# A change to a kernel

A Trainium2 kernel in Tile for eight cores. Each change is traced through the code before it is run; then its result is given, and at the end why.

## The inputs

From the reference program:

~~~python
D_MODEL = 1024
BATCH = 1
SEQ = 256
DEPTH = 2
CONV_WIDTH = 512
CONV_HEADS = 8
CONV_HEAD_DIM = CONV_WIDTH // CONV_HEADS
CONV_K = 3
GMLP_WIDTH = 512
GMLP_HEADS = 4
GMLP_HEAD_DIM = GMLP_WIDTH // GMLP_HEADS
CHUNK = 128
MIX_WIDTH = CONV_WIDTH + GMLP_WIDTH
IN_PROJ_WIDTH = 3 * CONV_WIDTH + 2 * GMLP_WIDTH
D_FF_DENSE = 2816
N_EXPERTS = 8
TOP_K = 2
D_FF_EXPERT = 3584
N_DENSE = (DEPTH + 1) // 2
N_MOE = DEPTH // 2
ALPHA = (2 * DEPTH) ** 0.25
BETA = (8 * DEPTH) ** -0.25
LN_EPS = 1e-5
RMS_EPS = 1e-6
kernel_name = "hybrid_conv_sgu_moe_deepnorm"
_drawn_inputs = setup_float32
def setup_float32(seed: int = 0) -> dict:
    key = jax.random.key(0)
    ks = jax.random.split(key, 24)
    n = jax.random.normal
    f32 = jnp.float32
    return {
        "x": n(ks[0], (BATCH, SEQ, D_MODEL), f32),
        "w_in": n(ks[1], (DEPTH, D_MODEL, IN_PROJ_WIDTH), f32) * D_MODEL ** -0.5,
        "conv_w": n(ks[2], (DEPTH, CONV_K, CONV_WIDTH), f32) * CONV_K ** -0.5,
        "v_g": 1.0 + 0.01 * n(ks[3], (DEPTH, GMLP_WIDTH), f32),
        "v_b": 0.01 * n(ks[4], (DEPTH, GMLP_WIDTH), f32),
        "w_s": n(ks[5], (DEPTH, GMLP_HEADS, CHUNK, CHUNK), f32) * CHUNK ** -0.5,
        "b_s": 1.0 + 0.01 * n(ks[6], (DEPTH, GMLP_HEADS, CHUNK), f32),
        "out_g": 1.0 + 0.01 * n(ks[7], (DEPTH, MIX_WIDTH), f32),
        "w_out": n(ks[8], (DEPTH, MIX_WIDTH, D_MODEL), f32) * (BETA * MIX_WIDTH ** -0.5),
        "ln1_g": 1.0 + 0.01 * n(ks[9], (DEPTH, D_MODEL), f32),
        "ln1_b": 0.01 * n(ks[10], (DEPTH, D_MODEL), f32),
        "ln2_g": 1.0 + 0.01 * n(ks[11], (DEPTH, D_MODEL), f32),
        "ln2_b": 0.01 * n(ks[12], (DEPTH, D_MODEL), f32),
        "w_gate": n(ks[13], (N_DENSE, D_MODEL, D_FF_DENSE), f32) * D_MODEL ** -0.5,
        "w_up": n(ks[14], (N_DENSE, D_MODEL, D_FF_DENSE), f32) * D_MODEL ** -0.5,
        "w_down": n(ks[15], (N_DENSE, D_FF_DENSE, D_MODEL), f32) * (BETA * D_FF_DENSE ** -0.5),
        "w_router": n(ks[16], (N_MOE, D_MODEL, N_EXPERTS), f32) * D_MODEL ** -0.5,
        "we_gate": n(ks[17], (N_MOE, N_EXPERTS, D_MODEL, D_FF_EXPERT), f32) * D_MODEL ** -0.5,
        "we_up": n(ks[18], (N_MOE, N_EXPERTS, D_MODEL, D_FF_EXPERT), f32) * D_MODEL ** -0.5,
        "we_down": n(ks[19], (N_MOE, N_EXPERTS, D_FF_EXPERT, D_MODEL), f32) * (BETA * D_FF_EXPERT ** -0.5),
    }
def setup_float32(seed=0):
    import zlib
    import numpy as np
    out = dict(_drawn_inputs(seed))
    spreads = {}
    factors = {'v_g': 8.0,
     'v_b': 8.0,
     'b_s': 8.0,
     'out_g': 8.0,
     'ln1_g': 3.076,
     'ln1_b': 2.963,
     'ln2_g': 3.458,
     'ln2_b': 3.134}
    for name, (base, spread) in spreads.items():
        noise = np.random.default_rng([zlib.crc32(name.encode()), seed]).standard_normal(out[name].shape)
        drawn = base * np.exp(spread * noise) if base else spread * noise
        out[name] = __import__('jax').numpy.asarray(drawn.astype(out[name].dtype))
    for name, factor in factors.items():
        out[name] = (out[name] * factor).astype(out[name].dtype)
    return out
def setup_inputs():
    return {k: jnp.asarray(v).astype(jnp.bfloat16) for k, v in setup_float32(0).items()}
~~~

## The kernel

This version passes the check below. Parts that the changes do not touch are left out, as marked.

~~~python
import concourse.bass as bass
import concourse.tile as tile
from concourse import mybir
BF = mybir.dt.bfloat16
F32 = mybir.dt.float32
I32 = mybir.dt.int32
ALU = mybir.AluOpType
ACT = mybir.ActivationFunctionType
AX = mybir.AxisListType
G8 = [list(range(8))]
CORES = ("core_a", "core_b", "hbm")
PAIRS = ("core_a", "core_b")
# ... lines 13 to 20 left out
        "v_g": (None, PAIRS),
        "v_b": (None, PAIRS),
        "w_s": (None, PAIRS, None, None),
        "b_s": (None, PAIRS, None),
        "w_out": (None, None, CORES),
        "w_gate": (None, None, CORES),
        "w_up": (None, None, CORES),
        "w_down": (None, CORES, None),
        "we_gate": (None, PAIRS, None, "hbm"),
        "we_up": (None, PAIRS, None, "hbm"),
        "we_down": (None, PAIRS, "hbm", None),
    }
def order(tc, i, after, what):
    tc.add_manual_dep(i.ins, after.ins.name,
                      mybir.DependencyInfo(mybir.DependencyClass.NoSync, mybir.DependencyReason.DATA), reason=what)
class InOrder:
    def __init__(self, tc, engine):
        self.tc, self.engine, self.last = tc, engine, None
    def chain(self, i):
        if self.last is not None:
            order(self.tc, i, self.last, "program order")
        self.last = i
        return i
# ... lines 44 to 49 stand in the diff
        self.V = InOrder(tc, tc.nc.vector)
        self.S = InOrder(tc, tc.nc.scalar)
        self.T = InOrder(tc, tc.nc.tensor)
        self.prev = []
    def bulk(self, dst, src, window):
        i = self.tc.nc.sync.dma_start(out=dst, in_=src)
        if len(self.prev) >= window:
            self.tc.add_manual_dep(
                i.ins, self.prev[-window].ins.name,
                mybir.DependencyInfo(mybir.DependencyClass.Sync, mybir.DependencyReason.DATA),
                reason="window of weight loads")
        self.prev.append(i)
def load_small(tc, k, ins, pid):
    nc = tc.nc
    W = k.wp
    a = nc.scalar
    grp = pid // 2
    st = k.stage = W.tile([128, 128], BF, name="stage")
    k.V.memset(st[:], 0.0)
    for i, nm in enumerate(["ln1_g", "ln1_b", "ln2_g", "ln2_b"]):
        a.dma_start(out=st[i * 16:(i + 1) * 16, :], in_=ins[nm].rearrange("l (dt p) -> (l dt) p", p=128))
    a.dma_start(out=st[64:70, :], in_=ins["conv_w"].rearrange("l k n -> (l k) n"))
    a.dma_start(out=st[70:72, :], in_=ins["v_g"][:, :])
# ... lines 73 to 81 left out
def load_all(tc, k, ins, pid):
    nc = tc.nc
    W = k.wp
# ... lines 85 to 90 left out
    def mixer_w(l, groups, window):
# ... lines 92 to 94 left out
        src = ins["w_in"][l].rearrange("(kt p) (g n) -> p kt g n", p=128, n=512)
        for g in groups:
            k.bulk(w[:, :, g, :], src[:, :, g, bass.ds(grp * 128, 128)], window)
    def mixer_wo(l):
        w = W.tile([128, 8, 128], BF, name=f"wo{l}")
        k.bulk(w[:], ins["w_out"][l].rearrange("(kt p) d -> p kt d", p=128), 2)
# ... lines 101 to 103 left out
    k.wg = W.tile([128, 8, 352], BF, name="wg")
    k.wu = W.tile([128, 8, 352], BF, name="wu")
    for t, nm in ((k.wg, "w_gate"), (k.wu, "w_up")):
        src = ins[nm][0].rearrange("(kt p) f -> p kt f", p=128)
        for hf in range(2):
            k.bulk(t[:, hf * 4:hf * 4 + 4, :], src[:, hf * 4:hf * 4 + 4, :], 2)
    k.wd = W.tile([128, 3, 1024], BF, name="wd")
    for f, n in enumerate(FD):
        k.bulk(k.wd[0:n, f, :], ins["w_down"][0, f * 128:f * 128 + n], 2)
    mixer_w(1, (4, 3, 1, 2, 0), 2)
    mixer_wo(1)
    k.wr = W.tile([128, 8, 8], BF, name="wr")
    k.bulk(k.wr[:], ins["w_router"][0].rearrange("(dt p) e -> p dt e", p=128), 2)
    k.gbrow = W.tile([128, 1024], BF, name="gbrow")
    nc.gpsimd.memset(k.gbrow[:], 0.0)
    k.bulk(k.gbrow[0:1, :], ins["ln1_g"][1:2, :], 2)
    k.bulk(k.gbrow[32:33, :], ins["ln1_b"][1:2, :], 2)
def load_experts(tc, k, ins):
    gsrc = ins["we_gate"][0].rearrange("e (kt p) f -> e p kt f", p=128)
    usrc = ins["we_up"][0].rearrange("e (kt p) f -> e p kt f", p=128)
    esrc = ins["we_down"][0].rearrange("e (ft p) d -> e p ft d", p=128)
    k.eg, k.eu, k.ed = [], [], []
    def slots():
# ... lines 127 to 133 stand in the diff
            for i in range(n):
                yield t[:, i, :]
        while True:
            yield k.ep.tile([128, 2048], BF, name="ew")[:]
    free = slots()
    n = 0
    yield
    for j in range(14):
# ... lines 142 to 148 stand in the diff
    for j in range(14):
        t = next(free).rearrange("p (a d) -> p a d", a=2)
        for hf in range(2):
            k.bulk(t[:, hf, :], esrc[j // 7, :, (j % 7) * 2 + hf, :], 5)
        k.ed.append(t)
        yield
def eye(nc, k, t, n):
    k.V.memset(t[:], 1.0)
    nc.gpsimd.affine_select(out=t[:], in_=t[:], pattern=[[1, n]], compare_op=ALU.is_equal,
                            fill=0.0, base=0, channel_multiplier=-1)
def consts(tc, k):
    nc = tc.nc
    C = k.cp
    V = k.V
    k.ident = C.tile([128, 128], BF, name="ident")
    eye(nc, k, k.ident, 128)
    k.identf = C.tile([128, 128], F32, name="identf")
    V.tensor_copy(k.identf[:], k.ident[:])
    io = C.tile([128, 256], F32, name="iota")
    nc.gpsimd.iota(out=io[:], pattern=[[1, 256]], base=0, channel_multiplier=0, allow_small_or_imprecise_dtypes=True)
    k.iota = io
    k.nf = C.tile([128, 1], F32, name="nf")
    V.tensor_copy(k.nf[:], io[:, bass.ds(k.pid % 2, 1)])
# ... lines 172 to 179 left out
    for i, off in enumerate((2, -126)):
        nc.gpsimd.affine_select(out=k.idw[:, i, :], in_=k.idw[:, i, :], pattern=[[1, 130]], compare_op=ALU.is_equal,
                                fill=0.0, base=-off, channel_multiplier=-1)
# ... lines 183 to 214 left out
    ps = k.ps.tile([128, 128], BF, name="bank")
# ... lines 216 to 253 left out
def start_x(tc, k):
    nc = tc.nc
    xg = k.act.tile([128, 8, 1, 258], BF, name="xg0")
    nc.gpsimd.memset(xg[:, :, :, 0:2], 0.0)
    for n in range(2):
        ps = k.ps.tile([128, 8, 128], BF, name="bank")
        for dt in range(8):
            k.T.transpose(ps[:, dt, :], k.x_tm[:, n, dt * 128:(dt + 1) * 128], k.ident[:])
        dst = xg[:, :, 0, 2 + n * 128:2 + (n + 1) * 128]
        k.V.tensor_copy(dst, ps[:])
    k.xg = xg
    k.xs = k.act.tile([128, 256], F32, name="xs")
    k.V.tensor_copy(k.xs[:], xg[:, bass.ds(k.pid, 1), 0, 2:258].rearrange("p o t -> p (o t)"))
def rank2_rows(tc, k, lhs_gb, w_of, n, name):
    ps = k.ps.tile([33, n], F32, name="bank")
# ... lines 269 to 271 left out
    k.S.copy(t[:], ps[:])
# ... lines 273 to 275 left out
    ps = k.ps.tile([128, 6, 33], F32, name="bank")
# ... lines 277 to 284 left out
    k.V.tensor_scalar(out=k.nc_f[:], in0=ps[:, :, 0], scalar1=-1.0, scalar2=None, op0=ALU.mult)
    k.V.tensor_copy(k.e_f[:], ps[:, :, 32])
def rep_rows(tc, k, row, n, name):
    nc = tc.nc
    ps = k.ps.tile([128, 2, n], F32, name="bank")
    for i in range(2):
        k.T.matmul(ps[:, i, :], lhsT=k.sel2[:, i, :], rhs=row[:], start=True, stop=True)
    t = k.cp.tile([128, 2, n], F32, name=name)
    k.V.tensor_copy(t[:], ps[:])
    return t
def pre_rows(tc, k):
    w = k.win[1]
    k.ce_p = rank2_rows(tc, k, k.gb[1, 0], lambda kt: w[:, kt, 0:4, :].rearrange("p g n -> p (g n)"), 512, "ce_p")
    k.ce_v = rank2_rows(tc, k, k.gb[1, 0], lambda kt: w[:, kt, 4, :], 128, "ce_v")
    k.ce_r = rank2_rows(tc, k, k.gb[0, 1], lambda kt: k.wr[:, kt, :], 8, "ce_r")
def pre_rep(tc, k):
    V = k.V
    k.ceV = rep_rows(tc, k, k.ce_v, 128, "ceV")
    k.ceB = rep_rows(tc, k, k.ce_r, 8, "ceB")
    k.lnwr = k.cp.tile([128, 9], F32, name="lnwr")
    V.tensor_copy(k.lnwr[:, 0:1], k.lnw[:])
    V.tensor_scalar(out=k.lnwr[:, 1:9], in0=k.wr[:, bass.ds(k.pid, 1), :].rearrange("p o e -> p (o e)"),
                    scalar1=own_g(k, 0, 1), scalar2=None, op0=ALU.mult)
def mixer(tc, k, l, cc, sems, gap=lambda: None):
# ... lines 309 to 314 stand in the diff
    first = l == 0
    s_v, s_c, s_s = sems
    n0 = k.n0
    def proj(ps, g, width):
        off = n0 if width == 130 else n0 + 2
        i = 0
        for a in range(hl):
            for kt in range(8):
                mm(ps, lhsT=w[:, kt, g, :], rhs=xg[:, kt, a, bass.ds(off, width)], start=i == 0 and g in (3, 1),
                   stop=first and i == 8 * hl - 1, skip_group_check=True)
                i += 1
    pv = k.ps.tile([128, 128], F32, name="bank")
    i = 0
    for a in range(hl):
# ... lines 329 to 335 stand in the diff
    else:
        token_stats(tc, k, False)
# ... lines 338 to 362 stand in the diff
        V.reduce_sum(out=tot[:], in_=sta[:].rearrange("p (h n) f -> p n f h", n=2)[:, bass.ds(k.n, 1), :, :]
                     .rearrange("p o f h -> p (o f) h"), axis=AX.X)
        mu = A.tile([128, 1], F32, name="vmu")
        V.tensor_scalar(out=mu[:], in0=tot[:, 0:1], scalar1=1.0 / 512, scalar2=None, op0=ALU.mult)
        nv = A.tile([128, 1], F32, name="vnv")
        V.scalar_tensor_tensor(out=nv[:], in0=tot[:, 0:1], scalar=mu[:], in1=tot[:, 1:2], op0=ALU.mult, op1=ALU.subtract)
# ... lines 369 to 375 stand in the diff
        V.tensor_scalar(out=t0[:], in0=hp[:, 0:128], scalar1=k.par[:, cw:cw + 1], scalar2=None, op0=ALU.mult)
        for j in (1, 2):
            V.scalar_tensor_tensor(out=t0[:], in0=hp[:, j:j + 128], scalar=k.par[:, cw + j:cw + j + 1],
                                   in1=t0[:], op0=ALU.mult, op1=ALU.add)
    if first:
        params(tc, k)
        proj(pu[:, 0, :], 3, 128)
        k.S.activation(u[:], pu[:, 0, :], ACT.Gelu)
# ... lines 384 to 390 stand in the diff
        V.tensor_mul(hp[:], c_sb[:], pch[:, 1, :])
        conv_taps()
        proj(pu[:, 1, :], 0, 128)
        V.tensor_mul(y[:, 0, :], pu[:, 1, :], t0[:])
    else:
        proj(pu[:, 0, :], 3, 128)
        proj(pch[:, 0, :], 1, 130)
        proj(pch[:, 1, :], 2, 130)
        dg = A.tile([128, 3, 130], F32, name="dgw")
        V.tensor_mul(dg[:], k.idw[:, 0, :].unsqueeze(1).broadcast_to([128, 3, 130]),
                     own[:, 0:3].unsqueeze(2).broadcast_to([128, 3, 130]))
        V.tensor_mul(dg[:, :, 0:2], k.idw[:, 1, 0:2].unsqueeze(1).broadcast_to([128, 3, 2]),
                     own[:, 3:6].unsqueeze(2).broadcast_to([128, 3, 2]))
# ... lines 404 to 419 stand in the diff
        rank2(pch[:, 1, :], 2, 130)
        proj(pu[:, 1, :], 0, 128)
# ... lines 422 to 442 stand in the diff
           skip_group_check=True)
        k.S.activation(rr[:, i, :], pss[:, i, :], ACT.Ln, bias=k.eps_rms[:])
        k.S.activation(rr[:, i, :], rr[:, i, :], ACT.Exp, scale=-0.5)
    def share(i, sem):
        yn = A.tile([128, 2, 128], BF, name=f"yn{i}")
        V.scalar_tensor_tensor(out=yf[:, i, :], in0=y[:, i, :], scalar=k.par[:, 72 + 2 * l + i:73 + 2 * l + i],
                               in1=rr[:, i, :], op0=ALU.mult, op1=ALU.mult)
        V.tensor_copy(yn[:, 0, :], yf[:, i, :])
        V.tensor_sub(yn[:, 1, :], yf[:, i, :], yn[:, 0, :])
        ya = k.d[f"ya{i}"]
        inc = cc.remote_dma_broadcast_einops(ya[:], yn[:], remote_sem=sem, repeat="R p h t -> S p R h t")
# ... lines 454 to 460 stand in the diff
    rms(1)
    ys = share(1, s_s)
    pm = k.ps.tile([128, 256], F32, name="bank")
    def contract(i, ya):
        v = ya[:].rearrange("p (j n) h t -> p j h n t", n=2)
        for j in range(4):
            for a in range(2):
                mm(pm[:].rearrange("p (n t) -> p n t", n=2), lhsT=k.wo[l][:, i * 4 + j, :], rhs=v[:, j, a],
                   start=i == 0 and j == 0 and a == 0, stop=i == 1 and j == 3 and a == 1)
    gap()
    contract(0, yc)
    contract(1, ys)
    return pm
def send_z(tc, k, pm, a, l, route=False):
    nc = tc.nc
    A = k.act
    V = k.V
    if route:
        xg = A.tile([128, 8, 256], BF, name="xg")
        dst, pat, w = xg[:], "R p t -> S p R t", 10
    else:
        xg = A.tile([128, 8, 2, 258], BF, name="xg")
        nc.gpsimd.memset(xg[:, :, :, 0:2], 0.0)
        dst, pat, w = xg[:, :, :, 2:258], "R p h t -> S p R h t", 2
    sta = A.tile([128, 8, 2 * w], F32, name=f"zsta{w}")
    with tc.collective(replica_groups=G8, shared_outs=[dst, sta[:]], sems=2) as cc:
        s_z, s_t = cc.sems
        z = A.tile([128, 256], F32, name="zown")
        V.scalar_tensor_tensor(out=z[:], in0=k.xs[:], scalar=ALPHA, in1=pm, op0=ALU.mult, op1=ALU.add)
# ... lines 490 to 497 left out
        inc = cc.remote_dma_broadcast_einops(dst, mine[:, 0, :] if route else mine[:], remote_sem=s_z, repeat=pat)
        cc.wait_inc(s_z, inc, acquire=[dst])
        k.xg = xg
# ... lines 501 to 509 left out
        inc = cc.remote_dma_broadcast_einops(sta[:], st[:], remote_sem=s_t, repeat="R p f -> S p R f")
        cc.wait_inc(s_t, inc, acquire=[sta[:]])
# ... lines 512 to 514 left out
    A = k.act
    V = k.V
    half = A.tile([128, n], I32, name=f"nr_h{n}")
    V.tensor_scalar(out=half[:], in0=var[:].bitcast(I32), scalar1=1, scalar2=None, op0=ALU.arith_shift_right)
    g = A.tile([128, n], I32, name=f"nr_g{n}")
    V.tensor_scalar(out=g[:], in0=half[:], scalar1=-1.0, scalar2=float(0x5F3759DF), op0=ALU.mult, op1=ALU.add)
# ... lines 521 to 524 left out
        V.scalar_tensor_tensor(out=t[:], in0=t[:], scalar=-0.5, in1=var[:], op0=ALU.mult, op1=ALU.mult)
        V.scalar_tensor_tensor(out=out[:], in0=t[:], scalar=1.5, in1=y, op0=ALU.add, op1=ALU.mult)
        y = out[:]
def token_stats(tc, k, on_act):
    nc = tc.nc
    A = k.act
    V = k.V
    w = k.zsta.shape[2] // 2
    tot = A.tile([128, 2, w], F32, name=f"ztot{w}")
    V.reduce_sum(out=tot[:].rearrange("p n i -> p (n i)"), in_=k.zsta[:].rearrange("p r f -> p f r"), axis=AX.X)
# ... lines 535 to 537 left out
    V.tensor_scalar(out=k.nmu[:], in0=k.mu, scalar1=-1.0, scalar2=None, op0=ALU.mult)
# ... lines 539 to 541 left out
    V.scalar_tensor_tensor(out=var[:], in0=tot[:, :, w - 1], scalar=LN_EPS, in1=m2[:], op0=ALU.add, op1=ALU.subtract)
# ... lines 543 to 555 left out
        k.V.tensor_scalar(out=dg[:, n, :], in0=k.identf[:], scalar1=what[:, n:n + 1], scalar2=None, op0=ALU.mult)
    ps = k.ps.tile([128, 256], F32, name="bank")
    k.T.matmul(ps[:], lhsT=k.onesf[:], rhs=dg[:].rearrange("p n t -> p (n t)"), start=True, stop=True)
    return ps
def ln_rows(tc, k):
    A = k.act
    V = k.V
# ... lines 563 to 565 left out
    k.S.copy(k.mu_rep[:], pmu[:])
    pr = replicate(tc, k, k.rs, "rs")
    k.S.copy(k.rs_rep[:], pr[:])
def own_slice(tc, k, a, l):
    nc = tc.nc
    A = k.act
    V = k.V
# ... lines 573 to 576 left out
    V.tensor_scalar(out=xs[:], in0=t[:], scalar1=own_g(k, a, l), scalar2=own_b(k, a, l), op0=ALU.mult, op1=ALU.add)
    k.xs = xs
def dense_ffn(tc, k):
    nc = tc.nc
    A = k.act
    V = k.V
    mm = k.T.matmul
    hs = []
    tmp = A.tile([128, 4096], BF, name="ffn")
# ... lines 586 to 588 left out
    def gate_up(f):
        n = FD[f]
        pg = k.ps.tile([128, 2, 256], F32, name="bank")
        for a, w in ((0, k.wg), (1, k.wu)):
            for i in range(16):
                mm(pg[0:n, a, :], lhsT=w[:, i % 8, f * 128:f * 128 + n], rhs=k.xg[:, i % 8, i // 8, 2:258],
                   start=i == 0, stop=i == 15)
        return pg
    def hidden(f, pg):
        n = FD[f]
        t, sg, hf = t_f, sg_f, hf_f
# ... lines 600 to 605 left out
        V.scalar_tensor_tensor(out=hf[0:n, :], in0=t[0:n, 1, :], scalar=k.e_f[0:n, f * 2 + 1:f * 2 + 2], in1=sg[0:n, :],
                               op0=ALU.add, op1=ALU.mult)
        h = tmp[:, 2048 + f * 512:2560 + f * 512].rearrange("p (a t) -> p a t", a=2)
        k.S.copy(h[0:n, 0, :], hf[0:n, :])
        V.tensor_sub(h[0:n, 1, :], hf[0:n, :], h[0:n, 0, :])
# ... lines 611 to 621 left out
    send = A.tile([128, 2, 8, 128], F32, name="fsend")
    recv = A.tile([128, 2, 8, 128], F32, name="frecv")
    pm = A.tile([128, 256], F32, name="pm")
    def down(f, half):
        n = FD[f]
        cols = slice(0, 256) if half is None else slice(half * 128, half * 128 + 128)
        for dt in range(8):
            for a in range(2):
                mm(k.acc[dt // 2][:, dt % 2, cols], lhsT=k.wd[0:n, f, dt * 128:(dt + 1) * 128], rhs=hs[f][0:n, a, cols],
                   start=f == 0 and a == 0 and dt % 2 == 0, stop=f == 2 and a == 1, skip_group_check=True)
    with tc.collective(replica_groups=G8, shared_outs=[recv[:]], sems=2) as cc:
        down(0, None)
        down(1, None)
        for half in range(2):
            down(2, half)
            for j in range(4):
                dst = send[:, half, 2 * j:2 * j + 2, :]
                src = k.acc[j][:, :, half * 128:half * 128 + 128]
                if j % 2 == 0:
                    V.tensor_copy(dst, src)
                else:
                    k.S.copy(dst, src)
            inc = cc.remote_dma_broadcast_einops(recv[:, half], send[:, half].rearrange("p s t -> p (s t)"),
                                                 remote_sem=cc.sems[half], rearrange="R p (S f) -> S p R f")
            cc.wait_inc(cc.sems[half], inc, acquire=[recv[:, half]])
# ... lines 647 to 649 left out
        V.reduce_sum(out=pm[:, half * 128:half * 128 + 128], in_=recv[:, half].rearrange("p r t -> p t r"), axis=AX.X)
    return pm
def route(tc, k):
    nc = tc.nc
    A = k.act
    V = k.V
    mm = k.T.matmul
    pgs = k.pgs = [k.ps.tile([128, 2, 256], F32, name="bank") for j in range(4)]
    for t in pgs:
        mm(t[:].rearrange("p a c -> p (a c)"), lhsT=k.onesb[0:1, :], rhs=k.zero[:], start=True, stop=True)
    zt = []
    for n in range(2):
        for hf in range(2):
            ps = k.acc[n * 2 + hf][:].rearrange("p a c -> p (a c)")
            for dt in range(4):
                mm(ps[:, dt * 128:(dt + 1) * 128], lhsT=k.xg[:, hf * 4 + dt, n * 128:(n + 1) * 128], rhs=k.ident[:],
# ... lines 666 to 671 left out
    mx = A.tile([128, 2, 8], F32, name="mx")
    ix = A.tile([128, 2, 8], mybir.dt.uint32, name="ix")
    for n in range(2):
        V.scalar_tensor_tensor(out=lg[:, n, :], in0=k.ceB[:, 0, :], scalar=k.nmu[:, n:n + 1], in1=k.tot[:, n, 1:9],
                               op0=ALU.mult, op1=ALU.add)
    for n in range(2):
        V.scalar_tensor_tensor(out=lg[:, n, :], in0=lg[:, n, :], scalar=k.rs[:, n:n + 1], in1=k.ceB[:, 1, :],
                               op0=ALU.mult, op1=ALU.add)
    pst = pgs[0][0:33, 0, :].rearrange("p (n t) -> p n t", n=2)
    for n in range(2):
        mm(pst[:, n, :], lhsT=k.stg[:, n, :], rhs=k.identf[:], start=True, stop=True, skip_group_check=True)
    k.S.copy(k.rows2[0:33], pst)
    for n in range(2):
        for hf in range(2):
            mm(zt[n * 2 + hf], lhsT=k.rows2[:, n, :], rhs=k.gbrow[:, hf * 512:(hf + 1) * 512], start=False, stop=True,
               skip_group_check=True)
    late = A.tile([128, 2, 2048], BF, name="fsend")
    ztm = late[:, 0].rearrange("p (n d) -> p n d", n=2)
    for n in range(2):
        for hf in range(2):
            k.S.activation(ztm[:, n, hf * 512:(hf + 1) * 512], zt[n * 2 + hf], ACT.Identity, scale=k.rs[:, n:n + 1])
    k.S.preload_act_table(ACT.Silu)
    for n in range(2):
        V.max(out=mx[:, n, :], in_=lg[:, n, :])
    for n in range(2):
        V.max_index(out=ix[:, n, :], in_max=mx[:, n, :], in_values=lg[:, n, :])
    m = A.tile([128, 2, 2, 2], F32, name="selm")
    for e in range(2):
        V.tensor_scalar(out=m[:, :, :, e], in0=ix[:, :, 0:2], scalar1=k.pidf[:, e:e + 1], scalar2=None, op0=ALU.is_equal)
    selb = A.tile([128, 2, 2], BF, name="selb")
    V.tensor_add(selb[:], m[:, :, 0, :], m[:, :, 1, :])
    sel = A.tile([128, 2, 2], F32, name="sel")
    V.tensor_add(sel[:], m[:, :, 0, :], m[:, :, 1, :])
    pp = pgs[1][:, 0, 0:6].rearrange("p (i e) -> p i e", e=2)
    mm(pp[:, 2, :], lhsT=k.onesb[:], rhs=selb[:, 0, :], start=True, stop=False, skip_group_check=True)
    mm(pp[:, 2, :], lhsT=k.onesb[:], rhs=selb[:, 1, :], start=False, stop=True, skip_group_check=True)
    mm(pp[:, 0, :], lhsT=k.tri[:], rhs=selb[:, 0, :], start=True, stop=True, skip_group_check=True)
    mm(pp[:, 1, :], lhsT=k.tri[:], rhs=selb[:, 1, :], start=True, stop=False, skip_group_check=True)
    mm(pp[:, 1, :], lhsT=k.onesb[:], rhs=selb[:, 0, :], start=False, stop=True, skip_group_check=True)
    cnt = A.tile([1, 2], I32, name="cnt")
    V.tensor_scalar(out=cnt[:], in0=pp[0:1, 2, :], scalar1=1.0, scalar2=None, op0=ALU.max)
    pos = A.tile([128, 2, 2], F32, name="pos")
    V.tensor_copy(pos[:], pp[:, 0:2, :])
    G = A.tile([128, 2, 2, 256], BF, name="G")
    def onehot(e):
        for n in range(2):
            V.tensor_scalar(out=G[:, e, n, :], in0=k.iota[:], scalar1=pos[:, n, e:e + 1], scalar2=sel[:, n, e:e + 1],
                            op0=ALU.is_equal, op1=ALU.mult)
    onehot(0)
    (ld,), cns = nc.values_load_multi_w_load_instructions(cnt[0:1, 0:2], engines=[mybir.EngineType.PE], min_val=1, max_val=256)
    k.T.chain(ld)
    regs = []
    for e in range(2):
        regs.append(nc.tensor.shape_register(e))
        k.T.move_shape([regs[e]], [[(1, cns[e])]])
    def mmn(e, out, lhsT, rhs, **kw):
        k.T.matmul(out.shape_from_register(regs[e]), lhsT=lhsT, rhs=rhs.shape_from_register(regs[e]), **kw)
    k.mmn = mmn
    k.xe = [late[:, 1].rearrange("p (dt c) -> p dt c", dt=8)]
    def gather(e, banks):
        for j in range(4):
            ps = banks[j]
            for i in range(2):
                dt = j * 2 + i
                for n in range(2):
                    mmn(e, ps[:, i, :], ztm[:, n, dt * 128:(dt + 1) * 128], G[:, e, n, :], start=i == 0 and n == 0, stop=n == 1,
                        skip_group_check=True)
            if j % 2 == 0:
                V.tensor_copy(k.xe[e][:, j * 2:j * 2 + 2, :], ps[:])
            else:
# ... lines 742 to 749 stand in the diff
    d = A.tile([128, 2], F32, name="rd")
    V.tensor_sub(d[:], k.mx[:, :, 0], k.mx[:, :, 1])
    th = A.tile([128, 2], F32, name="rth")
    k.S.activation(th[:], d[:], ACT.Tanh, scale=0.5)
    sg = A.tile([128, 2, 2], F32, name="rsg")
    V.tensor_sub(sg[:], k.m[:, :, 0, :], k.m[:, :, 1, :])
    V.tensor_mul(sg[:], sg[:], th[:].unsqueeze(2).broadcast_to([128, 2, 2]))
    V.tensor_add(sg[:], sg[:], k.sel[:])
    gate = A.tile([128, 2, 2], F32, name="gate")
    V.tensor_scalar(out=gate[:], in0=sg[:], scalar1=0.5, scalar2=None, op0=ALU.mult)
    for e in range(2):
        for n in range(2):
            V.tensor_scalar(out=k.G[:, e, n, :], in0=k.G[:, e, n, :], scalar1=gate[:, n, e:e + 1], scalar2=None, op0=ALU.mult)
def spill_sizes(tc, k):
    nc = tc.nc
    V = k.V
    big = k.act.tile([1, 2], I32, name="big")
    V.tensor_tensor(out=big[:, 0:1], in0=k.cnt[:, 0:1], in1=k.cnt[:, 1:2], op=ALU.max)
# ... lines 768 to 782 stand in the diff
        for c in range(2):
            for n in range(2):
                k.T.transpose(k.ps_scat[:, e, c, n, :], k.G[:, e, n, c * 128:(c + 1) * 128], k.ident[:])
def scatter_copy(tc, k):
    k.scat = k.act.tile([128, 2, 2, 2, 128], BF, name="S")
    k.V.tensor_copy(k.scat[:], k.ps_scat)
def moe(tc, k, mid):
    A = k.act
    V = k.V
    hbuf = []
    for name, shape, n in (("wg", [128, 11, 256], 11), ("wu", [128, 11, 256], 11), ("wd", [128, 12, 256], 6)):
        t = k.wp.tile(shape, BF, name=name)
        hbuf += [t[:, i, :] for i in range(n)]
    for i in range(2 * FT):
        e, pg = i // FT, k.pgs[i % 4]
        for a, w in ((0, k.eg), (1, k.eu)):
            for kt in range(8):
                k.mmn(e, pg[:, a, :], w[i // 2][:, kt, (i % 2) * 128:(i % 2) * 128 + 128], k.xe[e][:, kt, :],
                      start=kt == 0, stop=kt == 7)
        sg = A.tile([128, 256], F32, name="esg", bufs=2)
        k.S.activation(sg[:], pg[:, 0, :], ACT.Silu)
        V.tensor_mul(hbuf[i], sg[:], pg[:, 1, :])
        if i in mid:
            mid[i]()
    k.S.preload_act_table_set(LNEXP)
    return hbuf
def moe_down(tc, k, hbuf, at):
    k.acc8 = k.acc + k.pgs
    def one(i, q, j):
        w = k.ed[i // 2][:, i % 2, :].rearrange("p (d q) -> p q d", q=4)
        e = i // FT
        k.mmn(e, k.acc8[q * 2 + j][:, e, :], w[:, q, j * 128:(j + 1) * 128], hbuf[i], start=i == 0, stop=i % FT == FT - 1,
              skip_group_check=True)
    for i in range(2 * FT - LASTF):
# ... lines 817 to 819 left out
    for q in range(4):
        for i in range(LASTF):
            at(q, i * 2)
            for j in range(2):
                one(2 * FT - LASTF + i, q, j)
def own_diag(tc, k):
    k.dgo = [k.act.tile([128, 2, 128], F32, name="dg_" + nm) for nm in ("mu", "rs")]
    for i, c in enumerate((own_g(k, 0, 1), own_b(k, 0, 1), own_g(k, 1, 1), own_b(k, 1, 1))):
        k.V.tensor_scalar(out=k.dgo[i // 2][:, i % 2, :], in0=k.identf[:], scalar1=c, scalar2=None, op0=ALU.mult)
def own_mm(tc, k):
    for i in range(2):
        k.T.matmul(k.acc[1][:, i, :], lhsT=k.onesf[:], rhs=k.dgo[i][:].rearrange("p a b -> p (a b)"), start=i == 0, stop=True,
                   skip_group_check=True)
    k.p2 = k.acc[1][:].rearrange("p a (b c) -> p (a b) c", b=2)
    k.ps_x = k.acc[2][:, 0, :].rearrange("p (n t) -> p n t", n=2)
    for n in range(2):
        k.T.transpose(k.ps_x[:, n, :], k.z[:, n * 128:(n + 1) * 128], k.identf[:])
def own_tm(tc, k):
    A = k.act
    V = k.V
    k.gbo = A.tile([128, 4, 128], F32, name="gbo")
    k.S.copy(k.gbo[:], k.p2)
    x = k.xtm = A.tile([128, 2, 128], F32, name="xtm")
    ars = A.tile([128, 2], F32, name="ars")
    V.tensor_scalar(out=ars[:], in0=k.rs[:], scalar1=ALPHA, scalar2=None, op0=ALU.mult)
    for n in range(2):
        V.tensor_scalar(out=x[:, n, :], in0=k.ps_x[:, n, :], scalar1=k.mu[:, n:n + 1], scalar2=ars[:, n:n + 1],
                        op0=ALU.subtract, op1=ALU.mult)
    V.tensor_mul(x[:], x[:], k.gbo[:, 0, :].unsqueeze(1).broadcast_to([128, 2, 128]))
# ... lines 849 to 861 stand in the diff
        for e in range(2):
            ps = k.acc8[q * 2 + c][:, e, :]
            for j in range(2):
                src = k.yT[:, q * 2 + j, e, c * 128:(c + 1) * 128]
                dst, idn = ps[:, j * 128:(j + 1) * 128], k.ident[:]
                if c:
                    dst, idn = dst.shape_from_register(k.r128), idn.shape_from_register(k.r128)
                k.T.matmul(dst, lhsT=src, rhs=idn, start=e == 0 and j == 0, stop=True, skip_group_check=True)
    V.tensor_copy(k.ytm[:, 0, 0, q, :], k.acc8[q * 2][:, 0, :])
    k.S.copy(k.ytm[:, 1, 0, q, :], k.acc8[q * 2][:, 1, :])
    for e in range(2):
        k.S.activation(k.ytm[:, e, 1, q, :].shape_from_register(k.a256), k.acc8[q * 2 + 1][:, e, :].shape_from_register(k.a256),
                       ACT.Copy)
def tail_send(tc, k, q, cc):
    ps = k.acc8[q * 2]
    for n in range(2):
        for c in range(2):
            for e in range(2):
                dst, src = ps[:, n, :], k.ytm[:, e, c, q, :]
                if c:
                    dst, src = dst.shape_from_register(k.r256), src.shape_from_register(k.r256)
                k.T.matmul(dst, lhsT=k.scat[:, e, c, n, :], rhs=src, start=n == 0 and c == 0 and e == 0, stop=c == 1 and e == 1,
                           skip_group_check=True)
    for n in range(2):
        dst = k.send2[:, q, :, n, :]
        src = ps[:, n, :].rearrange("p (r d) -> p r d", r=8)
        if n == 0:
            k.V.tensor_copy(dst, src)
        else:
            k.S.copy(dst, src)
    recv = k.trecv[:, q]
    inc = cc.remote_dma_broadcast_einops(recv, k.send2[:, q].rearrange("p r n d -> p (r n d)"), remote_sem=cc.sems[q],
                                         rearrange="R p (S f) -> S p R f")
    cc.wait_inc(cc.sems[q], inc, acquire=[recv])
def tail_sum(tc, k, q):
    ps = k.acc8[q * 2 + 1][:, 0, 0:64].rearrange("p (n d) -> p n d", n=2)
    for r in range(8):
        k.T.matmul(ps.rearrange("p n d -> p (n d)"), lhsT=k.ident[:], rhs=k.trecv[:, q, r], start=r == 0, stop=r == 7)
    h = slice(q, 128, 4)
    k.V.tensor_add(k.zt[:, :, h], k.xtm[:, :, h], ps)
    for n in range(2):
        k.S.activation(k.zt2[:, n, h], k.zt[:, n, h], ACT.Square, accum_out=k.fst[:, q * 4 + 2 + n:q * 4 + 3 + n])
    k.V.reduce_sum(out=k.fst[:, q * 4:q * 4 + 2], in_=k.zt[:, :, h], axis=AX.X)
def finish(tc, k, out, down):
# ... lines 906 to 911 stand in the diff
    k.zt = A.tile([128, 2, 128], F32, name="zown")
    k.zt2 = A.tile([128, 2, 128], F32, name="z2")
# ... lines 914 to 929 stand in the diff
            tail_sum(tc, k, q)
        inc = cc.remote_dma_broadcast_einops(sta[:], st[:], remote_sem=cc.sems[4], repeat="R p f -> S p R f")
        cc.wait_inc(cc.sems[4], inc, acquire=[sta[:]])
        z = k.zt
        V.tensor_mul(z[:], z[:], k.gbo[:, 2, :].unsqueeze(1).broadcast_to([128, 2, 128]))
        tot = A.tile([128, 4], F32, name="ftot")
        V.reduce_sum(out=tot[:], in_=sta[:].rearrange("p r (q f) -> p f (r q)", q=4), axis=AX.X)
        m2 = A.tile([128, 2], F32, name="fm2")
        V.scalar_tensor_tensor(out=m2[:], in0=tot[:, 0:2], scalar=2.0 ** -20, in1=tot[:, 0:2], op0=ALU.mult, op1=ALU.mult)
        mu = A.tile([128, 2], F32, name="fmu")
        V.tensor_scalar(out=mu[:], in0=tot[:, 0:2], scalar1=-1.0 / 1024, scalar2=None, op0=ALU.mult)
        rs = A.tile([128, 2], F32, name="frs")
        V.scalar_tensor_tensor(out=rs[:], in0=tot[:, 2:4], scalar=1.0 / 1024, in1=m2[:], op0=ALU.mult, op1=ALU.subtract)
        k.S.activation(rs[:], rs[:], ACT.Ln, bias=k.eps_ln[:])
        k.S.activation(rs[:], rs[:], ACT.Exp, scale=-0.5)
        for n in range(2):
            V.scalar_tensor_tensor(out=z[:, n, :], in0=k.gbo[:, 2, :], scalar=mu[:, n:n + 1], in1=z[:, n, :],
                                   op0=ALU.mult, op1=ALU.add)
        for n in range(2):
            ob = A.tile([128, 128], BF, name=f"ob{n}")
            V.scalar_tensor_tensor(out=ob[:], in0=z[:, n, :], scalar=rs[:, n:n + 1], in1=k.gbo[:, 3, :],
                                   op0=ALU.mult, op1=ALU.add)
            inc = cc.remote_dma_broadcast_einops(allo[:, n], ob[:], remote_sem=cc.sems[5 + n], repeat="R p d -> S p R d")
            cc.wait_inc(cc.sems[5 + n], inc, acquire=[allo[:, n]])
    for n, q in ((0, nc.sync), (1, nc.scalar)):
        q.dma_start(out=out[0, n * 128:(n + 1) * 128, :], in_=allo[:, n].rearrange("p r d -> p (r d)"))
def mix_block(tc, k, l, gap):
    A = k.act
# ... lines 958 to 960 left out
    with tc.collective(replica_groups=G8, shared_outs=[t[:] for t in d.values()], sems=3) as cc:
        pm = mixer(tc, k, l, cc, cc.sems, gap)
    return pm
def kernel(tc, ins, outs):
# ... lines 965 to 968 left out
    k.n0 = (pid % 2) * 128
    with (
        tc.sbuf_pool(name="wp", bufs=1) as k.wp,
        tc.sbuf_pool(name="cp", bufs=1) as k.cp,
        tc.sbuf_pool(name="act", bufs=1) as k.act,
        tc.sbuf_pool(name="ep", bufs=EP) as k.ep,
        tc.psum_pool(name="pacc", bufs=1) as pacc,
        tc.psum_pool(name="ps", bufs=4) as k.ps,
    ):
        k.acc = [pacc.tile([128, 2, 256], F32, name=f"acc{j}") for j in range(4)]
        load_small(tc, k, ins, pid)
        load_all(tc, k, ins, pid)
        k.S.preload_act_table(ACT.Gelu)
        consts(tc, k)
        start_x(tc, k)
        loads = load_experts(tc, k, ins)
        def load(n):
            for _ in range(n):
                next(loads)
        load(EP + 1)
        pm = mix_block(tc, k, 0, lambda: None)
        load(4)
        send_z(tc, k, pm[:], 0, 0)
        pre_ffn(tc, k)
        pm = dense_ffn(tc, k)
        load(4)
        send_z(tc, k, pm[:], 1, 0)
        pre_rep(tc, k)
        def gap():
            own_slice(tc, k, 1, 0)
        pm = mix_block(tc, k, 1, gap)
        load(4)
        send_z(tc, k, pm[:], 0, 1, True)
# ... lines 1002 to 1013 stand in the diff
~~~

## The check

Each version is built for the chip and then run in the instruction-level simulator with its race detector on. The run must end, and the outputs must be finite and agree with the reference within bounds. A version can fail by a data race, a semaphore race, a deadlock, NaN or inf, wrong values, a read of memory that it has not written, or a refusal by the build. The simulator fills memory that was never written with NaN and refuses most reads of bytes that still belong to an earlier tile. Tile gives a tile its slot at its first write; tiles of one tag take their slots in the order in which the code first writes them, while other ready work may be reordered; a deadlock over slots is found when the kernel is built.

## Change 1, to the kernel above

~~~diff
--- before.py
+++ after.py
@@ -44,6 +44,16 @@
     def __getattr__(self, name):
         f = getattr(self.engine, name)
         return lambda *a, **kw: self.chain(f(*a, **kw))
+class Arena:
+    def __init__(self, t):
+        self.t, self.off = t[:].rearrange("p a b -> p (a b)"), 0
+    def f32(self, *shape):
+        n = 1
+        for d in shape:
+            n *= d
+        v = self.t[:, self.off:self.off + 2 * n].bitcast(F32)
+        self.off += 2 * n
+        return v if len(shape) == 1 else v.rearrange("p (a b) -> p a b", a=shape[0])
 class K:
     def __init__(self, tc):
         self.tc = tc
@@ -127,7 +137,7 @@
         for _ in range(EP):
             yield k.ep.tile([128, 2048], BF, name="ew")[:]
         for pool, name, n in ((k.wp, "win0", 2), (k.wp, "x_tm", 1), (k.act, "xg0", 1), (k.act, "ffn", 2), (k.act, "frecv", 2),
-                              (k.wp, "win1", 2), (k.act, "ya0", 1), (k.act, "ya1", 1), (k.act, "xg", 1)):
+                              (k.wp, "win1", 2), (k.act, "ya0", 1), (k.act, "ya1", 1), (k.act, "arena", 3), (k.act, "xg", 1)):
             t = pool.tile([128, 2 if name == "xg" else n, 2048], BF, name=name)
             if name == "xg":
                 k.xe.append(t[:, 1, :].rearrange("p (dt c) -> p dt c", dt=8))
@@ -142,7 +152,7 @@
         for lst, src in ((k.eg, gsrc), (k.eu, usrc)):
             t = next(free).rearrange("p (kt f) -> p kt f", kt=8)
             for hf in range(4):
-                k.bulk(t[:, hf * 2:(hf + 1) * 2, :], src[j // 7, :, hf * 2:(hf + 1) * 2, (j % 7) * 256:(j % 7 + 1) * 256], 5 if n < EP + 8 else 8)
+                k.bulk(t[:, hf * 2:(hf + 1) * 2, :], src[j // 7, :, hf * 2:(hf + 1) * 2, (j % 7) * 256:(j % 7 + 1) * 256], 4 if n < 30 else 8)
             lst.append(t)
             n += 1
             yield
@@ -309,6 +319,7 @@
     nc = tc.nc
     A = k.act
     V = k.V
+    k.ar = Arena(A.tile([128, 3, 2048], BF, name="arena"))
     xg, w = k.xg, k.win[l]
     hl = xg.shape[2]
     mm = k.T.matmul
@@ -329,7 +340,7 @@
         for kt in range(8):
             mm(pv[:], lhsT=xg[:, kt, a, bass.ds(n0 + 2, 128)], rhs=w[:, kt, 4, :], start=i == 0, stop=i == 8 * hl - 1)
             i += 1
-    gv = A.tile([128, 128], F32, name="gv")
+    gv = k.ar.f32(128)
     st = A.tile([128, 2], F32, name="vst")
     if first:
         gin = pv[:]
@@ -338,25 +349,25 @@
         own = A.tile([128, 6], F32, name="own_s")
         for i, what in ((0, k.nmu), (2, k.rs), (1, k.sd)):
             V.tensor_copy(own[:, i:i + 1], what[:, bass.ds(k.n, 1)])
-        gt = A.tile([128, 128], F32, name="gt")
+        gt = k.ar.f32(128)
         V.scalar_tensor_tensor(out=gt[:], in0=k.ceV[:, 0, :], scalar=own[:, 0:1], in1=pv[:], op0=ALU.mult, op1=ALU.add)
         V.scalar_tensor_tensor(out=gt[:], in0=gt[:], scalar=own[:, 2:3], in1=k.ceV[:, 1, :], op0=ALU.mult, op1=ALU.add)
         for i, what in enumerate((k.nmu, k.sd, k.rs)):
             V.tensor_mul(own[:, 3 + i:4 + i], what[:, 0:1], k.nf[:])
         gin = gt[:]
     k.S.activation(gv[:], gin, ACT.Gelu, accum_out=st[:, 0:1])
-    gv2 = A.tile([128, 128], F32, name="gv2")
+    gv2 = k.ar.f32(128)
     k.S.activation(gv2[:], gv[:], ACT.Square, accum_out=st[:, 1:2])
     sta = k.d["vsta"]
     inc = cc.remote_dma_broadcast_einops(sta[:], st[:], remote_sem=s_v, repeat="R p f -> S p R f")
     cc.wait_inc(s_v, inc, acquire=[sta[:]])
     pu = k.ps.tile([128, 2, 128], F32, name="bank")
     pch = k.ps.tile([128, 2, 130], F32, name="bank")
-    u = A.tile([128, 128], F32, name="u")
-    y = A.tile([128, 2, 128], F32, name="y")
-    hp = A.tile([128, 130], F32, name="hp")
+    u = k.ar.f32(128)
+    y = k.ar.f32(2, 128)
+    hp = k.ar.f32(130)
     cw = 64 + l * 3
-    t0 = A.tile([128, 128], F32, name="cv")
+    t0 = k.ar.f32(128)
     pz = k.ps.tile([128, 128], F32, name="bank")
     def v_norm():
         tot = A.tile([128, 2], F32, name="vtot")
@@ -369,7 +380,7 @@
         V.tensor_scalar(out=nv[:], in0=nv[:], scalar1=-1.0 / 512, scalar2=LN_EPS, op0=ALU.mult, op1=ALU.add)
         rs = A.tile([128, 1], F32, name="vrs")
         rsqrt(tc, k, nv, rs, 1)
-        vn = A.tile([128, 128], F32, name="vn")
+        vn = k.ar.f32(128)
         V.tensor_scalar(out=vn[:], in0=gv[:], scalar1=mu[:], scalar2=rs[:], op0=ALU.subtract, op1=ALU.mult)
         mm(pz[:], lhsT=vn[:], rhs=k.wct[:, l, :], start=True, stop=True)
     def conv_taps():
@@ -384,7 +395,7 @@
         k.S.preload_act_table_set(LNEXP)
         params2(tc, k)
         proj(pch[:, 0, :], 1, 130)
-        c_sb = A.tile([128, 130], F32, name="c_sb")
+        c_sb = k.ar.f32(130)
         V.tensor_copy(c_sb[:], pch[:, 0, :])
         proj(pch[:, 1, :], 2, 130)
         v_norm()
@@ -404,16 +415,16 @@
         prow = k.acc[0][0:33, 0, 0:130]
         mm(prow, lhsT=k.sel33[:, 0, :], rhs=dg[:, 0, :], start=True, stop=False)
         mm(prow, lhsT=k.sel33[:, 1, :], rhs=dg[:, 1, :], start=False, stop=True)
-        rows = A.tile([33, 130], F32, name="rows")
-        V.tensor_copy(rows[:], prow)
+        rows = k.ar.f32(130)
+        V.tensor_copy(rows[0:33, :], prow)
         prw = k.acc[1][:, 0, 0:130]
         mm(prw, lhsT=k.onesf[:], rhs=dg[:, 2, :], start=True, stop=True)
-        rw = A.tile([128, 130], F32, name="rw")
-        rw2 = A.tile([128, 130], F32, name="rw2")
+        rw = k.ar.f32(130)
+        rw2 = k.ar.f32(130)
         V.tensor_copy(rw[:], prw)
         k.S.activation(rw2[:], prw, ACT.Square)
         def rank2(ps, g, width):
-            mm(ps, lhsT=k.ce_p[:, g * 128:(g + 1) * 128], rhs=rows[:, 130 - width:130], start=False, stop=True,
+            mm(ps, lhsT=k.ce_p[:, g * 128:(g + 1) * 128], rhs=rows[0:33, 130 - width:130], start=False, stop=True,
                skip_group_check=True)
         rank2(pu[:, 0, :], 3, 128)
         rank2(pch[:, 0, :], 1, 130)
@@ -422,21 +433,21 @@
         rank2(pu[:, 1, :], 0, 128)
         v_norm()
         ln_rows(tc, k)
-        ut = A.tile([128, 128], F32, name="ut")
+        ut = k.ar.f32(128)
         V.tensor_mul(ut[:], pu[:, 0, :], rw[:, 2:130])
         k.S.activation(u[:], ut[:], ACT.Gelu)
         k.S.preload_act_table_set(LNEXP)
-        c_sb = A.tile([128, 130], F32, name="c_sb")
+        c_sb = k.ar.f32(130)
         V.tensor_mul(c_sb[:], pch[:, 0, :], rw2[:])
         V.tensor_mul(hp[:], c_sb[:], pch[:, 1, :])
         conv_taps()
-        b_sb = A.tile([128, 128], F32, name="b_sb")
+        b_sb = k.ar.f32(128)
         V.tensor_mul(b_sb[:], pu[:, 1, :], rw[:, 2:130])
         V.tensor_mul(y[:, 0, :], b_sb[:], t0[:])
-    y2 = A.tile([128, 2, 128], F32, name="y2")
+    y2 = k.ar.f32(2, 128)
     pss = k.ps.tile([128, 2, 128], F32, name="bank")
-    rr = A.tile([128, 2, 128], F32, name="rr")
-    yf = A.tile([128, 2, 128], F32, name="yf")
+    rr = k.ar.f32(2, 128)
+    yf = k.ar.f32(2, 128)
     def rms(i):
         V.tensor_mul(y2[:, i, :], y[:, i, :], y[:, i, :])
         mm(pss[:, i, :], lhsT=(k.rms_c if i == 0 else k.rms_s)[:], rhs=y2[:, i, :], start=True, stop=True,
@@ -454,7 +465,7 @@
         cc.wait_inc(sem, inc, acquire=[ya[:]])
         return ya
     rms(0)
-    zz = A.tile([128, 128], F32, name="z")
+    zz = k.ar.f32(128)
     V.scalar_tensor_tensor(out=zz[:], in0=pz[:], scalar=k.par[:, 70 + l:71 + l], in1=k.zb[l][:], op0=ALU.mult, op1=ALU.add)
     V.tensor_mul(y[:, 1, :], zz[:], u[:])
     yc = share(0, s_c)
@@ -742,8 +753,10 @@
                 k.S.copy(k.xe[e][:, j * 2:j * 2 + 2, :], ps[:])
     gather(0, pgs)
     onehot(1)
+    k.cnt = cnt
+    spill_sizes(tc, k)
     k.gather1 = lambda: gather(1, k.acc)
-    k.G, k.cnt, k.mx, k.m, k.sel = G, cnt, mx, m, sel
+    k.G, k.mx, k.m, k.sel = G, mx, m, sel
 def scatter_gates(tc, k):
     A = k.act
     V = k.V
@@ -768,15 +781,21 @@
     V.tensor_scalar(out=big[:, 0:1], in0=big[:, 0:1], scalar1=128.5, scalar2=None, op0=ALU.is_gt)
     V.tensor_scalar(out=big[:, 1:2], in0=big[:, 0:1], scalar1=255.0, scalar2=1.0, op0=ALU.mult, op1=ALU.add)
     V.tensor_scalar(out=big[:, 0:1], in0=big[:, 0:1], scalar1=127.0, scalar2=1.0, op0=ALU.mult, op1=ALU.add)
+    k.big = big
+def spill_regs(tc, k):
+    nc = tc.nc
+    big = k.big
     (ld,), (n1, n2) = nc.values_load_multi_w_load_instructions(big[0:1, 0:2], engines=[mybir.EngineType.PE], min_val=1, max_val=256)
     k.T.chain(ld)
     k.r128, k.r256 = nc.tensor.shape_register(2), nc.tensor.shape_register(3)
     k.T.move_shape([k.r128], [[(1, n1)]])
     k.T.move_shape([k.r256], [[(1, n2)]])
-    (ld,), (_, n3) = nc.values_load_multi_w_load_instructions(big[0:1, 0:2], engines=[mybir.EngineType.Activation], min_val=1, max_val=256)
+    (ld,), (n0, n3) = nc.values_load_multi_w_load_instructions(big[0:1, 0:2], engines=[mybir.EngineType.Activation], min_val=1, max_val=256)
     k.S.chain(ld)
     k.a256 = nc.scalar.shape_register(0)
     k.S.move_shape([k.a256], [[(1, n3)]])
+    k.a128 = nc.scalar.shape_register(1)
+    k.S.move_shape([k.a128], [[(256, 2), (1, n0)]])
 def scatter_matrix(tc, k):
     k.ps_scat = k.acc[0][:].rearrange("p a c -> p (a c)").bitcast(BF).rearrange("p (e c n t) -> p e c n t", e=2, c=2, n=2)
     for e in range(2):
@@ -849,13 +868,11 @@
     V.scalar_tensor_tensor(out=x[:], in0=k.gbo[:, 1, :].unsqueeze(1).broadcast_to([128, 2, 128]), scalar=ALPHA, in1=x[:],
                            op0=ALU.mult, op1=ALU.add)
 def tail_copy(tc, k, q):
-    if q == 0:
-        k.yT = k.act.tile([128, 8, 2, 256], BF, name="frecv")
-        k.ytm = k.act.tile([128, 2, 2, 4, 256], BF, name="ffn")
-        k.send2 = k.act.tile([128, 4, 8, 2, 32], BF, name="send2")
-        tc.nc.gpsimd.memset(k.ytm[:, :, 1], 0.0)
-    k.V.tensor_copy(k.yT[:, q * 2], k.acc8[q * 2][:])
-    k.S.copy(k.yT[:, q * 2 + 1], k.acc8[q * 2 + 1][:])
+    k.V.tensor_copy(k.yT[:, q * 2, :, 0:128], k.acc8[q * 2][:, :, 0:128])
+    k.S.copy(k.yT[:, q * 2 + 1, :, 0:128], k.acc8[q * 2 + 1][:, :, 0:128])
+    for j in range(2):
+        k.S.activation(k.yT[:, q * 2 + j, :, 128:256].shape_from_register(k.a128),
+                       k.acc8[q * 2 + j][:, :, 128:256].shape_from_register(k.a128), ACT.Copy)
 def tail_turn(tc, k, q):
     V = k.V
     for c in range(2):
@@ -906,6 +923,11 @@
     nc = tc.nc
     A = k.act
     V = k.V
+    k.yT = A.tile([128, 8, 2, 256], BF, name="frecv")
+    k.ytm = A.tile([128, 2, 2, 4, 256], BF, name="ffn")
+    nc.gpsimd.memset(k.yT[:, :, :, 128:256], 0.0)
+    nc.gpsimd.memset(k.ytm[:, :, 1], 0.0)
+    k.send2 = A.tile([128, 2, 4, 8, 2, 32], BF, name="fsend")[:, 0]
     k.trecv = A.tile([128, 4, 8, 64], BF, name="ya1")
     sta = A.tile([128, 8, 16], F32, name="fsta")
     allo = A.tile([128, 2, 8, 128], BF, name="ya0")
@@ -914,16 +936,15 @@
     st = k.fst = A.tile([128, 16], F32, name="fst")
     with tc.collective(replica_groups=G8, shared_outs=[k.trecv[:], sta[:], allo[:]], sems=7) as cc:
         def at(q, i):
-            if q == 0:
-                return
-            if i == 0:
+            if q > 0 and i == 0:
                 tail_copy(tc, k, q - 1)
-            if i == 8:
+            if q > 0 and i == 18:
                 tail_turn(tc, k, q - 1)
-            if i == 16:
-                tail_send(tc, k, q - 1, cc)
+            if q > 1 and i == 6:
+                tail_send(tc, k, q - 2, cc)
         down(at)
         tail_copy(tc, k, 3)
+        tail_send(tc, k, 2, cc)
         tail_turn(tc, k, 3)
         tail_send(tc, k, 3, cc)
         for q in range(4):
@@ -1002,12 +1023,9 @@
         route(tc, k)
         for _ in loads:
             pass
-        def mids():
-            scatter_gates(tc, k)
-            spill_sizes(tc, k)
-        hbuf = moe(tc, k, {3: k.gather1, 9: mids, 15: lambda: scatter_matrix(tc, k), 17: lambda: scatter_copy(tc, k),
+        hbuf = moe(tc, k, {3: k.gather1, 7: lambda: scatter_gates(tc, k), 12: lambda: spill_regs(tc, k), 15: lambda: scatter_matrix(tc, k), 17: lambda: scatter_copy(tc, k),
                            18: lambda: own_diag(tc, k), 20: lambda: own_mm(tc, k), 23: lambda: own_tm(tc, k)})
         finish(tc, k, outs[0], lambda at: moe_down(tc, k, hbuf, at))
 LNEXP = "natural_log_exp_and_others"
-EP = 14
-LASTF = 10
+EP = 15
+LASTF = 14
~~~

### Trace

**Step 1. The hunks.**
- `Arena`: hands out F32 views of one BF tile.
- `load_experts`: tag "arena" gives three slots before "xg"; the gate/up window is 4.
- `mixer`: act tiles (`gv`, `gt`, `gv2`, `u`, `y`, `hp`, `t0`, `vn`, `c_sb`, `rows`, `rw`, `rw2`, `ut`, `b_sb`, `y2`, `rr`, `yf`, `zz`) become arena views.
- `route`: calls `spill_sizes`. A new `spill_regs` holds the register loads and adds `k.a128`.
- `tail_copy`: columns 0:128 are copied statically, 128:256 under `a128`.
- `finish`: allocates `yT` (frecv), `ytm` (ffn) and `send2` (fsend), with two memsets; `at` has new times.
- Mids move; EP goes from 14 to 15, LASTF from 10 to 14.

**Step 2. Does the arena hold all views?** The larger case is l=1. Nine views have 128 elements (gv, gt, gv2, u, t0, vn, ut, b_sb, zz): 1152. Four have 256 (y, y2, rr, yf): 1024. Five have 130 (hp, rows, rw, rw2, c_sb): 650. The sum is 2826 F32, and `self.off += 2 * n` ends at 5652 of 3*2048 = 6144. `self.off` counts BF elements and advances by `2 * n`, so each start is a multiple of 4 bytes, as the Trainium skill's SBUF page asks of fp32. The views do not overlap.

**Step 3. Is any view read before it is written, or outside its written part?** `rows` is now 128 partitions high but written only by `V.tensor_copy(rows[0:33, :], prow)`; its reader is `rhs=rows[0:33, 130-width:130]`. `gv` is written by the Gelu before Square and `v_norm`. `y` halves are written before `rms(0)` and `rms(1)` respectively; the rr halves come from the Ln. No uncovered byte is read.

**Step 4. Arena lifetime.** Three tiles carry the tag with one slot: mixer 0, mixer 1, the experts. Each is first written in code order. Mixer 0's views are last read by `share(1, s_s)`; the `yn` tiles that are sent are not arena views. Mixer 1 begins two phases later. Which load call reaches the expert arena? `load(EP + 1)` spends one `next` on the opening `yield`, so it fills n=0..14. Three `load(4)` calls reach n=26. The slots are win0 15,16; x_tm 17; xg0 18; ffn 19,20; frecv 21,22; win1 23,24; ya0 25; ya1 26. So arena 27..29 and xg 30 come in `for _ in loads`, after `route`. Mixer 1 is long past, so no write needs a later release.

**Step 5. `k.xe` and the xg tile.** `k.xe.append` runs when the generator reaches "xg", after `k.xe = [late...]` in `route`. Index 1 is therefore in place for `gather1` at mid 3. The weight half of that tile is now n=30, i.e. `ed[2]`, viewed `(a d)` with a=2; `xe[1]` is the other half. The slot waits on route's reads of the old `xg`, all earlier in code.

**Step 6. Do the expert loads deadlock?** There are 28 + 14 = 42 loads; 31 slots precede reuse, so 11 go to second-round "ew". Those take first-round slots n=0..10, holding `eg[0..5]` and `eu[0..4]`, which moe reads up to i=11. None of those moe steps needs an `ed`. No third round occurs. The window is `4 if n < 30`, and n stays under 28 in that loop, so it is always 4; each wait is on an earlier DMA of the same list, so no cycle forms.

**Step 7. Space.** Growth is 12288 (arena) + 4096 (one ew). Removed are 11304 bytes of tiles plus send2's 4*8*2*32*2 = 4096. The net is about 1 KiB before padding. The total cannot be formed from printed lines, so this stays a small risk.

**Step 8. `spill_sizes` early, `spill_regs` at 12.** `k.cnt = cnt` stands before the call. `big[:, 1:2]` is computed from the 0/1 flag before `big[:, 0:1]` is overwritten, giving (1,1) or (128,256). `k.big` is read at i=12; `r128`, `r256`, `a256`, `a128` are first used in the tail, which follows. `scatter_gates` at 7 rewrites `k.G` in place; its raw readers are `gather(0)` in route and `gather1` at 3, both earlier. `scatter_matrix` at 15 reads the gated values.

**Step 9. `a128` shape.** `[[(256, 2), (1, n0)]]` must fit both operands. `yT[:, q*2+j, :, 128:256]` has e step 256 and t step 1. `acc8[...][:, :, 128:256]` of a [128,2,256] tile has the same element steps. With n0=128 all is copied; with n0=1 one column per expert.

**Step 10. What fills the rest of yT?** `nc.gpsimd.memset(k.yT[:, :, :, 128:256], 0.0)` covers all q and both e, in SBUF, legal for GpSimd. With n0=1, columns 129..255 are zero; column 128 may be a stale PSUM value, as are columns past the count below 128. Are they finite? The banks held gate/up sums, gathers, `route`'s earlier results (the zero fill and the `zt` sums among them), `own_mm`'s results and the BF scatter bits of gates between 0 and 1, all finite as F32. Their scatter rows are zero because `G` is one-hot. `ytm[:, :, 1]` has its own memset, and `tail_send` reads its c=1 columns under `r256`.

**Step 11. PSUM in `tail_copy`.** Vector reads `acc8[q*2]` and Scalar now reads the same bank. The PSUM page calls two readers in one bank × quadrant a collision. Tile serializes two engines on one bank of a tensor, so these reads follow each other. Then `tail_turn` overwrites that bank only after both, through the tracked tile.

**Step 12. Tail schedule.** `at(q, i * 2)` passes 0..26, so 0, 6 and 18 occur. q=1: copy 0, turn 0. q=2: copy 1, send 0, turn 1. q=3: copy 2, send 1, turn 2. Then copy 3, send 2, turn 3, send 3. Each q is copied, turned and sent once in that order, and `cc.sems[q]` sees one increment and one wait. `down` for q touches only banks 2q and 2q+1.

**Step 13. LASTF=14.** The first loop covers i=0..13, all of e=0; lines 817-819 are left out. The q loop covers i=14..27, all e=1. `start=i == 0` clears the bank's bits, so i=14 finds clear bits in the e=1 half and overwrites there, as the PSUM page states.

**Step 14. Reused tags in `finish`.** frecv and ffn experts (`eu[9]`..`eg[11]`) are last read at moe i=23. fsend's `late` holds `ztm` and `xe[0]`, read until i=13. `send2` is 8192 bytes, equal to the tag's size; only its first half is written and read. ya0 and ya1 hold `eu[12]` and `eg[13]`, finished at i=27. All precede `finish` in code.

**Step 15. Weighing.** No fault was met. The riskiest new access is the two-dimensional register shape on the Scalar copy into `yT`; it is closed by matching steps in `[[(256, 2), (1, n0)]]` and by the `yT` memset for columns it leaves. The remaining doubt is space and register-shape handling that no printed line shows. The forecast is that this version passes.

Verdict before the run: it passes the check (chance of passing: 80 in 100).

### Result

The version passed the check.

## Why change 1 passed

A near version read memory that it had not written, or went out of bounds:

~~~text
concourse.bass_interp.WorkerFailure: Worker process crashed during simulation: 1 (exit code 1), 2 (exit code 1), 3 (exit code 1), 4 (exit code 1), 5 (exit code 1), 6 (exit code 1), 7 (exit code 1), 8 (exit code 1)
Worker 1 raised RuntimeError: Attempt to read data for sbuf tensor frecv_2167 (id: 242) accessed memory that's potentially conflicting with
- frecv_870 (line 141, id: 113)
~~~

From that version to this one:

~~~diff
--- before.py
+++ after.py
@@ -869,9 +869,4 @@
                            op0=ALU.mult, op1=ALU.add)
 def tail_copy(tc, k, q):
-    if q == 0:
-        k.yT = k.act.tile([128, 8, 2, 256], BF, name="frecv")
-        k.ytm = k.act.tile([128, 2, 2, 4, 256], BF, name="ffn")
-        k.send2 = k.act.tile([128, 2, 4, 8, 2, 32], BF, name="fsend")[:, 0]
-        tc.nc.gpsimd.memset(k.ytm[:, :, 1], 0.0)
     k.V.tensor_copy(k.yT[:, q * 2, :, 0:128], k.acc8[q * 2][:, :, 0:128])
     k.S.copy(k.yT[:, q * 2 + 1, :, 0:128], k.acc8[q * 2 + 1][:, :, 0:128])
@@ -929,4 +924,9 @@
     A = k.act
     V = k.V
+    k.yT = A.tile([128, 8, 2, 256], BF, name="frecv")
+    k.ytm = A.tile([128, 2, 2, 4, 256], BF, name="ffn")
+    nc.gpsimd.memset(k.yT[:, :, :, 128:256], 0.0)
+    nc.gpsimd.memset(k.ytm[:, :, 1], 0.0)
+    k.send2 = A.tile([128, 2, 4, 8, 2, 32], BF, name="fsend")[:, 0]
     k.trecv = A.tile([128, 4, 8, 64], BF, name="ya1")
     sta = A.tile([128, 8, 16], F32, name="fsta")
~~~

The easiest place to break is the second half of `yT`. `tail_copy` writes columns 128:256 only under `a128`; with `n0` = 1 that is one column per expert. `tail_turn` for c=1 nevertheless takes the whole block as weights: `src = k.yT[:, q * 2 + j, e, c * 128:(c + 1) * 128]`, since only `dst` and `idn` are shortened by `r128`. Columns 129 to 255 are therefore read whatever the counts are. The line that keeps this right is `nc.gpsimd.memset(k.yT[:, :, :, 128:256], 0.0)`.

The near version cleared only `ytm`. Its message names a read of frecv_2167 that meets frecv_870, the tile made by `t = pool.tile(...)` in `slots()`: expert weights that held the "frecv" slot earlier. The reader is likely the c=1 matmul of `tail_turn`, at counts of at most 128; the message names no instruction. The deciding rule comes from the check: bytes of a new tile that it never wrote still belong to the earlier one. Moving the allocations into `finish` puts the clearing ahead of `down(at)`; the clearing, not the place, removes the unwritten read. The two-engine reads of one `acc8` bank are ordered by Tile.

On a chip. No chip run of this version is shown, and a pass in the simulator leaves that open.

The trace in hindsight. The forecast was right. Step 10 decided it: it names the `yT` memset as what fills the columns that `a128` leaves, which is exactly the near version's fault.

Step 12 is false in "sees one increment and one wait": `rearrange=` is a push in which each of eight senders adds 2 to every receiver, so `cc.sems[q]` gains 16, and `wait_inc` only declares that count. The tail order in that step recounts correctly.

The sums recount: 5652 of 6144 arena elements, 31 slots for 42 loads, a net 984 bytes.

The pass settles step 7's space doubt and step 15's doubt over register shapes for the build and simulator. Step 13 rested partly on the left-out body of `moe_down`'s first loop, as it said.

To carry over. When a copy into a reused tile becomes register-sized, check every reader that still takes the full static block, and find the write that covers the columns the shortened copy leaves.
